# A change to a kernel

A Trainium2 kernel in raw Bass. Each change is traced through the code before it is run; then its result is given, and at the end why.

## The inputs

From the reference program:

~~~python
D_MODEL = 1024
BATCH = 1
SEQ = 256
DEPTH = 2
DEC_BATCH = 8
DEC_SEQ = 1
PAST_LEN = 2048
PAGE_SIZE = 128
RWKV_HEADS = 8
RWKV_HEAD_DIM = 64
RWKV_WIDTH = RWKV_HEADS * RWKV_HEAD_DIM
DECAY_LORA = 64
ICLR_LORA = 64
GATE_LORA = 128
GN_EPS = 64e-5
MLA_HEADS = 8
QK_NOPE_DIM = 64
QK_ROPE_DIM = 32
V_HEAD_DIM = 64
MLA_WIDTH = MLA_HEADS * V_HEAD_DIM
Q_LORA = 256
KV_LORA = 128
ROPE_THETA = 10000.0
MLA_SCALE = (QK_NOPE_DIM + QK_ROPE_DIM) ** -0.5
Q_BLOCK = 128
RWKV_PROJ = 3 * RWKV_WIDTH + DECAY_LORA + ICLR_LORA + GATE_LORA
MLA_PROJ = Q_LORA + KV_LORA + QK_ROPE_DIM
IN_PROJ = RWKV_PROJ + MLA_PROJ
MIX_WIDTH = RWKV_WIDTH + MLA_WIDTH
N_MEM = 256
MEM_HEADS = 4
MEM_HEAD_DIM = D_MODEL // MEM_HEADS
D_FF = 2816
RMS_EPS = 1e-6
kernel_name = 'hymba_rwkv7_mla_macaron_step'
~~~

The reference program's inputs, by name, type and shape:

~~~text
x_prompt: float32 [1, 256, 1024]
x_sample: float32 [8, 1, 1024]
cache_ckv: float32 [2, 160, 128, 128]
cache_krope: float32 [2, 160, 128, 32]
state_wkv: float32 [2, 8, 8, 64, 64]
state_shift: float32 [2, 8, 1792]
cache_mem_k: float32 [2, 8, 256, 4, 256]
cache_mem_v: float32 [2, 8, 256, 4, 256]
page_table: int32 [8, 16]
mem_prompt: float32 [1, 256, 1024]
norm_ffn1: float32 [2, 1024]
ffn1_w_gate: float32 [2, 1024, 2816]
ffn1_w_up: float32 [2, 1024, 2816]
ffn1_w_down: float32 [2, 2816, 1024]
norm_mix: float32 [2, 1024]
w_in: float32 [2, 1024, 2208]
shift_mu: float32 [2, 1792]
rwkv_w0: float32 [2, 512]
rwkv_w_up: float32 [2, 64, 512]
rwkv_a0: float32 [2, 512]
rwkv_a_up: float32 [2, 64, 512]
rwkv_g_up: float32 [2, 128, 512]
rwkv_k_k: float32 [2, 512]
rwkv_k_a: float32 [2, 512]
rwkv_r_k: float32 [2, 8, 64]
rwkv_gn_w: float32 [2, 512]
rwkv_gn_b: float32 [2, 512]
mla_q_norm: float32 [2, 256]
mla_w_uq: float32 [2, 256, 768]
mla_kv_norm: float32 [2, 128]
mla_w_uk: float32 [2, 128, 8, 64]
mla_w_uv: float32 [2, 128, 8, 64]
w_out: float32 [2, 1024, 1024]
norm_cross: float32 [2, 1024]
norm_mem: float32 [2, 1024]
mem_w_q: float32 [2, 1024, 1024]
mem_w_k: float32 [2, 1024, 1024]
mem_w_v: float32 [2, 1024, 1024]
mem_w_o: float32 [2, 1024, 1024]
norm_ffn2: float32 [2, 1024]
ffn2_w_gate: float32 [2, 1024, 2816]
ffn2_w_up: float32 [2, 1024, 2816]
ffn2_w_down: float32 [2, 2816, 1024]
norm_final: float32 [1024]
~~~

## The kernel

This version passes the check below. Parts that the changes do not touch are left out, as marked.

~~~python
from contextlib import ExitStack
import numpy as np
import concourse.bass as bass
from concourse import mybir
ALU = mybir.AluOpType
ACT = mybir.ActivationFunctionType
AX = mybir.AxisListType
F32 = mybir.dt.float32
I32 = mybir.dt.int32
P = 128
DEPTH, D, SEQ, NS = 2, 1024, 256, 8
NT = SEQ + NS
KD = D // P
FF = 2816
KF = FF // P
HT = NT // 2
KH = KD // 2
PAIRS = KD // 2
PARTS = (4, 4, 3)
NU, NC3 = KF, 3 * PAIRS
# ... lines 21 to 29 left out
CHUNK = 64
LEVELS = 6
MH, MD, NM = 4, 256, 256
MLA_SCALE = (NOPE + ROPE) ** -0.5
MEM_SCALE = MD ** -0.5
# ... lines 35 to 37 left out
VEC = {}
# ... lines 39 to 42 left out
NV = sum(t for _, t in VEC.values())
# ... lines 44 to 48 left out
NC_ = sum(t for _, t in CON.values())
# ... lines 50 to 66 left out
UNITS = [(0, 0, 4), (0, 4, 4)] + [(1, h, 2) for h in range(0, H, 2)]
class Signal:
    def __init__(self, name, sem, total, where, unit):
        self.name, self.sem, self.unit, self.where = name, sem, unit, where
        self.base, self.per = total
        self.count = {"before": 0, "layer": 0, "after": 0}
    def by(self, instruction, times=1):
        instruction.then_inc(self.sem, self.unit)
        self.count[self.where["phase"]] += times
    def grant(self, engine):
        engine.sem_inc(self.sem, self.unit)
        self.count["before"] += 1
    def at(self, k):
        phase = self.where["phase"]
        if phase == "before":
            return self.sem, self.unit * k
        if phase == "after":
            return self.sem, self.unit * (self.base + DEPTH * self.per + k)
        return self.sem, self.where["layer"] * (self.unit * self.per) + (k + self.base) * self.unit
class Milestone:
    def __init__(self, shared, places):
        self.shared, self.known, self.places = shared, places, []
    def by(self, instruction):
        self.shared.by(instruction)
        self.places.append(self.shared.count["layer"])
    def at(self, k):
        places = self.places if len(self.places) >= k else self.known
        return self.shared.at(places[k - 1] if places else 1)
# ... lines 95 to 105 left out
class Chain:
    def __init__(self, engine, done):
        self.engine, self.done = engine, done
    def __call__(self, instruction, signal=None):
        signal = signal or self.done
        signal.by(instruction)
        events = len(signal.places) if isinstance(signal, Milestone) else signal.count[signal.where["phase"]]
        self.engine.wait_ge(*signal.at(events))
class Region:
    def __init__(self, tensor, start, end):
        self.tensor, self.at, self.end = tensor, start, end
# ... lines 117 to 126 left out
def build(nc, t, totals):
    ctx = ExitStack()
    where = {"phase": "before", "layer": 0}
    signals, milestones = {}, {}
    def signal(name):
        if name in MILESTONE_OF:
            if name not in milestones:
                milestones[name] = Milestone(signal(MILESTONE_OF[name]), totals.get(name, []))
            return milestones[name]
        if name not in signals:
            unit = 16 if "loaded" in name or "spread" in name or "stored" in name else 1
            signals[name] = Signal(name, ctx.enter_context(nc.semaphore(name)), totals.get(name, (0, 0)), where, unit)
        return signals[name]
    def sbuf(name, shape, dtype=F32):
        return ctx.enter_context(nc.sbuf_tensor(name, shape, dtype))
    with ctx:
        ctx.enter_context(nc.allow_non_contiguous_dma("small strided pieces"))
        bank = [ctx.enter_context(nc.psum_tensor(f"bank{i}", [P, 512], F32)) for i in range(8)]
        con = sbuf("con", [P, NC_])
        vectors = sbuf("vectors", [P, DEPTH * NV + KD])
        vec = sbuf("vec", [P, NV])
        ones = sbuf("ones", [P, P])
        xT = sbuf("xT", [P, KD, NT])
        hT = sbuf("hT", [P, KD, NT])
        sq = sbuf("sq", [P, KD, NT])
        rstd = sbuf("rstd", [P, NT])
        next_gain = sbuf("next_gain", [P, KD])
        ring_a = sbuf("ring_a", [P, 2, 2, KD, P])
# ... lines 155 to 158 left out
        spare = sbuf("spare", [P, 1])
        page_table = sbuf("page_table", [1, NS * JS], I32)
        ARENA = 25140
        arena = sbuf("arena", [P, ARENA])
# ... lines 163 to 168 left out
        def v(name, k=0):
            at, _ = VEC[name]
# ... lines 171 to 176 left out
        squares, mem_squares, mem_r = sq[:, 2, :], sq[:, 3, :], sq[:, 4, 0:NM]
        r = Region(arena, 0, ARENA)
        hidden = r.take(KF, NT)
        silu = r.take(2, NT)
        hidden_t = r.take(KF // 2, 4, HT)
        sums = [r.take(3, KH * P) for _ in range(2)]
# ... lines 183 to 209 left out
        h_t = r.take(4, KH, HT)
# ... lines 211 to 257 left out
        kk = r.take(NJ, NT)
# ... lines 259 to 261 left out
        S = r.take(32, HD)
# ... lines 263 to 273 left out
        gate, bonus = w1, small[:, 0:NJ * NT].rearrange("p (j t) -> p j t", j=NJ)
# ... lines 275 to 285 left out
        def load_page(engine, loaded, layer, b, j, at, times=1):
# ... lines 287 to 303 left out
        unit_slots = far_units + [ring_a[:, u].rearrange("p g k n -> p (g k n)") for u in range(2)]
        down_all = ring_b[:].rearrange("p u k n -> p (u k n)")
        down_at = [4 * P * sum(PARTS[:c]) for c in range(4)]
        down_slots = [down_all[:, down_at[c]:down_at[c + 1]] for c in range(3)]
        product = [(bank[3 * u], bank[3 * u + 1], bank[3 * u + 2]) for u in range(2)]
        scratch = sq[:, 3:KD, :].rearrange("p k n -> p (k n)")
        left = [scratch[:, 660 * u:660 * u + 2 * HT] for u in range(2)]
        right = [scratch[:, 660 * u + 2 * HT:660 * u + 660] for u in range(2)]
        first_product, crossed = scratch[:, 660:660 + HT], scratch[:, 660 + HT:660 + 3 * HT]
        def quarter(slot, i, j):
            n = slot.shape[1] // 4
            return slot[:, n * (2 * i + j):n * (2 * i + j) + n]
        def tile_of(part, k):
            return part[:, P * k:P * k + P]
        def halves(ap):
            return ap[:, 0:HT], ap[:, HT:NT]
# ... lines 320 to 328 left out
        def mm(out, lhsT, rhs, start=True, stop=True):
            return nc.tensor.matmul(out, lhsT, rhs, start=start, stop=stop)
# ... lines 331 to 333 left out
        def wait_apart(engine, *waits):
            for s, value in waits:
                engine.wait_ge(s, value)
            if engine.engine in kept:
                engine.reg_alu(kept[engine.engine], kept[engine.engine], 16 * 3, ALU.bitwise_and)
# ... lines 339 to 344 stand in the diff
        @block.sync
        def _(sp):
            where["phase"] = "before"
            loaded = signal("inputs_loaded")
# ... lines 349 to 357 stand in the diff
                with sp.Fori(0, NU // 4) as i:
                    for n in range(4):
                        sp.wait_ge(*signal("unit_used").at(NU * f - 1 + 4 * i + n))
                        signal(f"unit_loaded{n}").by(sp.dma_start(
                            unit_slots[n], gu[layer, 4 * i + n + 2].rearrange("p g k n -> p (g k n)")), NU // 4)
                sp.wait_ge(loaded.sem, 16 * 3)
                for m in range(PAIRS):
                    for n in range(3):
                        sp.wait_ge(*signal("part_used").at(NC3 * f + max(0, 3 * (m - 1) + n + 1)))
# ... lines 367 to 378 left out
            def blocks(layer):
                for n in range(C_BLOCKS):
                    if n == C_OUT:
                        for b in range(2, NS):
                            sp.wait_ge(*(signal("pv_ready").at(b - 3) if b > 3 else signal("proj_ready").at(18)))
                            sp.sem_inc(signal("record_free").sem, 1)
                            _, numbers = nc.values_load_multi_w_load_instructions(
# ... lines 386 to 389 left out
                        sp.wait_ge(*signal("pv_ready").at(7))
                        sp.sem_inc(signal("record_free").sem, 1)
                    if n != C_EARLY:
                        m, slot, _ = place(n)
                        sp.wait_ge(*(used(m - C_SLOTS) if m >= C_SLOTS else signal("cross_ready").at(0)))
                        signal(f"block_loaded{slot}").by(
                            sp.dma_start(ring_c[:, slot], t["blocks"][layer, n]))
                    if n == C_OUT + 1:
                        sp.wait_ge(*signal("operands_ready").at(2))
                        for b in range(2):
                            signal(f"mem_k_loaded{b}").by(
                                sp.dma_start(mem_slot(b), t["mem_k"][layer, b].rearrange("p a b -> p (a b)")))
            where["phase"] = "layer"
            with sp.Fori(0, DEPTH) as layer:
                where["layer"] = layer
# ... lines 405 to 410 stand in the diff
                sp.wait_ge(*signal(name).at(done))
                signal("y_stored").by(sp.dma_start(t["y"][:, a:b, :], hT[:, a:b, :]))
            sp.wait_ge(*signal("y_stored").at(3))
        @block.gpsimd
        def _(pool):
# ... lines 416 to 421 stand in the diff
                where["layer"] = layer
                wait_apart(pool, signal("mix_added").at(0),
                           signal("cross_added").at(0))
                wait_apart(pool, signal("unit_used").at(3))
# ... lines 426 to 433 left out
                for b in range(2, NS):
# ... lines 435 to 437 left out
                    _, numbers = nc.values_load_multi_w_load_instructions(
# ... lines 439 to 463 left out
                wait_apart(pool, (signal("constants_loaded").sem, 16))
# ... lines 465 to 509 left out
            for k in range(5, KD):
                signal("final_share").by(nc.gpsimd.tensor_tensor(hT[:, k, :], hT[:, k, :], rstd[:], ALU.mult))
        @block.tensor
# ... lines 513 to 518 stand in the diff
            def ffn(f):
                def multiply(out, weights, operands, start=True, stop=True, ready=None):
                    for k, rhs in enumerate(operands):
                        for name, at in (ready or {}).get(k, ()):
                            pe.wait_ge(*signal(name).at(at))
                        last = nc.tensor.matmul(out, tile_of(weights, k), rhs, start=start and k == 0,
                                                stop=stop and k == len(operands) - 1, skip_group_check=True)
                    return last
                def h_half(j, half):
# ... lines 528 to 570 stand in the diff
                    d = 3 * m + c
                    s3, s2, s4 = (sums[(e + c) % 2][:, kind, 0:PARTS[c] * P] for kind in range(3))
                    first, last = c == 0, c == 2
# ... lines 574 to 578 left out
                    pe.wait_ge(*signal(f"down_loaded{c}").at(PAIRS * f + m + 1))
                    pe.wait_ge(*signal("hidden_ready").at(NU * f + 2 * (qs[-1] + 1)))
                    multiply(x[:, 0:HT], quarter(w, 0, 0), h(0, 0), first, last)
                    pe.wait_ge(*signal("part_sums_begun").at(NC3 * f + d + 1))
                    multiply(y[:, 0:HT], quarter(w, 1, 0), ht(0), first, last)
                    multiply(x[:, HT:2 * HT], quarter(w, 0, 1), h(1, 0), False, last)
                    pe.wait_ge(*signal("part_sums_ready").at(NC3 * f + d + 1))
                    multiply(x[:, 2 * HT:3 * HT], s2, ht(2), False, last)
# ... lines 587 to 601 stand in the diff
                        if e:
                            pe.wait_ge(*signal("unit_read").at(NU * f + NU))
                        pe.wait_ge(*signal("pair_read").at(PAIRS * f + 2 * i + e - 1))
                        for c in range(3):
                            part(2 * i + e, e, c, PAIRS // 2)
            def block_of(n):
# ... lines 608 to 610 left out
                _, slot, k = place(n)
                pe.wait_ge(*signal(f"block_loaded{slot}").at(k))
                return ring_c[:, slot, :]
            def project(first, tile, n, rhs, ready, width=NT, h=None):
# ... lines 615 to 618 left out
                for k in range(KD):
                    if h is not None and tile == 0:
                        pe.wait_ge(*signal("h_ready").at(h + k + 1))
# ... lines 622 to 624 left out
            def gate(n):
# ... lines 626 to 642 left out
            def mixing():
                pe.wait_ge(signal("constants_loaded").sem, 16)
                pe.wait_ge(*signal("pair_read").at(PAIRS - 1))
                w = block_of(C_IN).rearrange("p (u k n) -> p u k n", u=2, k=KD)
                for ks in (range(0, 6), range(6, KD)):
                    for n in range(2):
                        for k in ks:
                            if n == 0:
                                pe.wait_ge(*signal("h_ready").at(k + 1))
                            last = nc.tensor.matmul(bank[n][:, 0:NT], w[:, n, k, :], hT[:, k, :], start=k == 0,
# ... lines 653 to 660 stand in the diff
                    project(C_IN, n, n % 4, hT, "proj_ready")
                    if n == 5:
                        pe.wait_ge(*signal("mla_sq_ready").at(2))
# ... lines 664 to 719 left out
            def attention():
                def prompt_scores(u):
                    qt, h0, nh = UNITS[u]
# ... lines 723 to 737 left out
                def prompt_values(u):
# ... lines 739 to 745 left out
                    else:
                        two = rhs.rearrange("p (h k q) -> p h k q", h=2, k=2)
# ... lines 748 to 1066 left out
            def cross():
                for n in range(KD):
                    if n >= 4:
                        pe.wait_ge(*signal("mq_out").at(n - 3))
                    if n == 5:
                        pe.wait_ge(*signal("squares_added").at(2 * KD))
                        sum_squares(memory=True)
                    project(C_Q, n, n % 4, hx, "mq_ready", h=KD)
                    if n == 0:
                        pe.wait_ge(*signal("squares_added").at(KD))
# ... lines 1077 to 1172 left out
                for n in range(KD):
                    if n >= 4:
                        pe.wait_ge(*signal("cross_added").at(n - 3))
# ... lines 1176 to 1186 left out
                rwkv()
                mix_out()
                cross()
                ffn(1)
# ... lines 1191 to 1197 stand in the diff
            def run(out, in_, func=ACT.Copy, done=None, **more):
                chain(nc.scalar.activation(out, in_, func, **more), signal(done) if done else None)
            def root(ap):
                k = signal("root_ready").count[where["phase"]] + 1
                act.wait_ge(*signal("inverse_ready").at(k))
                run(ap, ap, ACT.Sqrt, "root_ready")
            def root_of_norm(width=NT):
                run(spare[:, 0:1], spare[:, 0:1], ACT.Sqrt)
                root(rstd[:, 0:width])
            def ffn(f):
                def copies(u, n, which, times=1):
                    a, c, bd = product[u]
                    for k, out, in_ in ((1, left[u][:, 0:HT], a[:, 0:HT]), (2, right[u][:, 2 * HT:3 * HT], c[:, 0:HT]),
                                        (3, left[u][:, HT:2 * HT], a[:, 0:HT]), (4, right[u][:, 0:2 * HT], bd[:, 0:2 * HT])):
                        if k in which:
                            act.wait_ge(*signal(f"product{k}_ready").at(NU * f + n + 1))
                            signal(f"copied{k}").by(nc.scalar.activation(out, in_, ACT.Copy), times)
# ... lines 1215 to 1234 stand in the diff
                    ACT.Square, "mla_sq_ready")
                run(sq[:, QT, :], ckv, ACT.Square, "mla_sq_ready")
                root(mla_r[:, 0, :])
                root(mla_r[:, 1, :])
# ... lines 1239 to 1276 left out
                def latents(u):
                    qt, h0, nh = UNITS[u]
# ... lines 1279 to 1294 left out
                def gate_rows(first):
                    act.wait_ge(*signal("gate_up").at(first // 2 + 1))
# ... lines 1297 to 1330 left out
            def rwkv():
# ... lines 1332 to 1334 left out
                def tokens(first, n):
                    for e in range(first, first + n):
                        act.wait_ge(*signal("tok_turned").at(e + 1))
                        if e < 8:
                            T, kind, b = turns[e]
# ... lines 1340 to 1376 left out
            def cross():
                root_of_norm()
                root(mem_r)
                def rows(n):
                    return m_rows[:, 2 * n:2 * n + 2, :].rearrange("p b m -> p (b m)")
                def exponentials(u):
                    act.wait_ge(*signal("m_max_ready").at(u + 1))
                    for i in range(2):
                        cols = slice(i * NM, i * NM + NM)
                        run(m_prob[:, u, cols], bank[SCORE_BANKS[u]][:, cols], ACT.Exp, "m_exp_ready" if i else None,
                            scale=MEM_SCALE, bias=m_st[:, 2 + u, i:i + 1], accum_out=m_st[:, 6, 2 * u + i:2 * u + i + 1])
# ... lines 1388 to 1418 left out
                for k in range(KD):
                    act.wait_ge(*signal("mo_ready").at(k + 1))
                    run(o[:, k, 0:SEQ], bank[SCORE_BANKS[k % 4]][:, 0:SEQ], done="mo_out")
                    if k >= 4:
                        n = k - 4
                        act.wait_ge(*signal("mo_turned").at(n + 1))
                        for b in range(2):
                            run(o[:, :, SEQ + 2 * n + b].rearrange("p (h t) -> p t h", t=2),
                                bank[(2, 3, 6, 7)[n]][:, 256 * b:256 * b + 256].rearrange(
# ... lines 1428 to 1438 stand in the diff
                where["layer"] = layer
                ffn(0)
                root_of_norm()
# ... lines 1442 to 1448 left out
        def _(dve):
# ... lines 1450 to 1452 left out
            def tt(out, a, b, op, done=None):
                chain(nc.vector.tensor_tensor(out, a, b, op), out_of(done))
# ... lines 1455 to 1469 left out
            def over(ap, *shape):
                return ap.rearrange("p (o n) -> p o n", o=1).broadcast_to(list(shape))
# ... lines 1472 to 1479 left out
            def stats(n, out, width=NT, into=6):
                dve.wait_ge(*signal("sumsq_ready").at(n))
                ts(out, bank[into][:, 0:width], 1.0 / D, ALU.mult, RMS_EPS, ALU.add)
                root_of_inverse(out)
            def add_square(src, into, part):
# ... lines 1485 to 1550 stand in the diff
                    dve.wait_ge(*signal("first_copied").at(PAIRS * f + m + 1))
                    tt(y[:, 0:NT].rearrange("p (a t) -> p a t", a=2), over(first_product, P, 2, HT),
                       one[:, HT:3 * HT].rearrange("p (a t) -> p a t", a=2), ALU.add)
                    tt(crossed.rearrange("p (a t) -> p a t", a=2), over(y[:, HT:NT], P, 2, HT),
                       two[:, 0:2 * HT].rearrange("p (a t) -> p a t", a=2), ALU.add)
                    tt(y[:, HT:3 * HT], crossed, three[:, 0:2 * HT], ALU.add)
                    tt(y[:, 3 * HT:4 * HT], crossed[:, HT:2 * HT], two[:, 0:HT], ALU.add, "pair_read")
# ... lines 1558 to 1602 stand in the diff
                add_pair(PAIRS - 1)
            def mixing():
                dve.wait_ge(signal("constants_loaded").sem, 16)
# ... lines 1606 to 1655 left out
                def sums(j):
# ... lines 1657 to 1672 left out
                for g in range(4):
                    rows = slice(32 * g, 32 * g + 32)
# ... lines 1675 to 1677 left out
                def row_maxima(u):
                    qt, _, nh = UNITS[u]
# ... lines 1680 to 1691 left out
                def normalise(u):
                    qt, _, nh = UNITS[u]
# ... lines 1694 to 1826 left out
            def rwkv():
# ... lines 1828 to 1861 left out
                def begin(T):
                    dve.wait_ge(*signal("at_ready").at(T + 1))
                    for o in range(2):
                        tt(X[T][:, NJ * o:NJ * o + NJ, :], bank[4 * T + 2 + o][:, 0:256].rearrange("p (j n) -> p j n", j=NJ),
                           over(c("neg0"), P, NJ, CHUNK), ALU.mult, "at_out" if o else None)
                    tt(X[T], X[T], over(c("eye"), P, H, CHUNK), ALU.add, "x_out")
# ... lines 1868 to 1894 left out
                for n in range(4):
                    T, cc = n // 2, n % 2
                    rows = slice(CHUNK * cc, CHUNK * cc + CHUNK)
# ... lines 1898 to 1933 left out
            def cross():
# ... lines 1935 to 1937 left out
                for n in range(KD):
# ... lines 1939 to 1943 left out
                    if n == 4:
                        dve.wait_ge(*signal("sumsq_ready").at(4))
# ... lines 1946 to 1980 left out
                clear(squares)
                for n in range(KD):
                    dve.wait_ge(*signal("cross_ready").at(n + 1))
# ... lines 1984 to 1992 stand in the diff
            chain(nc.vector.memset(ones[:], 1.0), signal("ones_ready"))
            dve.wait_ge(*signal("inputs_loaded").at(3))
# ... lines 1995 to 2026 stand in the diff
            where["phase"] = "after"
            stats(1, rstd[:])
            for k in range(KD):
# ... lines 2030 to 2033 left out
def lay_out_constants():
    con = np.zeros((P, NC_), np.float32)
    def put(name, a):
        at, n = CON[name]
# ... lines 2038 to 2071 left out
def kernel(**inputs):
# ... lines 2073 to 2076 left out
    def cols(w, n):
        _, k, m = w.shape
        return w.reshape(L, k // P, P, m // n, n).transpose(0, 3, 2, 1, 4)
    def rows(v):
        return v.reshape(L, -1, P).transpose(0, 2, 1)
    arrays = {"constants": lay_out_constants()}
    for f in ("ffn1", "ffn2"):
        arrays[f"{f}_gu"] = np.stack([cols(a[f"{f}_w_gate"], P), cols(a[f"{f}_w_up"], P)], 3)
        down = cols(a[f"{f}_w_down"], P).reshape(L, PAIRS, 2, P, KF // 2, 2, P).transpose(0, 1, 3, 2, 5, 4, 6)
# ... lines 2086 to 2091 stand in the diff
                          + [w_in[:, :, j * P:j * P + P] for j in MIXED], 2)
    def pairs(w):
        t = cols(w, P)
        return t.reshape(L, t.shape[1] // 2, 2, P, KD, P).transpose(0, 1, 3, 2, 4, 5).reshape(L, -1, P, 2 * D)
# ... lines 2096 to 2118 left out
    arrays = {k: np.ascontiguousarray(v) for k, v in arrays.items()}
# ... lines 2120 to 2123 left out
    for _ in range(2):
# ... lines 2125 to 2141 left out
    return tuple(np.ascontiguousarray(o) for o in out)
~~~

## The check

Each version is built for the chip and then run in the instruction-level simulator with its race detector on. The run must end, and the outputs must be finite and agree with the reference within bounds. A version can fail by a data race, a semaphore race, a deadlock, NaN or inf, wrong values, a read of memory that it has not written, or a refusal by the build. The simulator fills memory that was never written with NaN and refuses most reads of bytes that still belong to an earlier tile.

## Change 1, to the kernel above

~~~diff
--- before.py
+++ after.py
@@ -339,6 +339,10 @@
         def keep_register(engine):
             kept[engine.engine] = engine.alloc_register("kept")
             engine.reg_mov(kept[engine.engine], 16 * 3)
+        def stage(engine, layer, name):
+            again = engine.alloc_register(name)
+            engine.reg_alu(again, layer, 0, ALU.add)
+            where["layer"] = engine.snap(again, min_val=0, max_val=DEPTH - 1)
         def use_register(engine):
             engine.wait_ge(signal("inputs_loaded").sem, engine.snap(kept[engine.engine]))
         block = ctx.enter_context(nc.Block())
@@ -349,9 +353,10 @@
             loaded.by(sp.dma_start(vectors[:], t["vectors"]))
             loaded.by(sp.dma_start(xT[:], t["x"]))
             loaded.by(sp.dma_start(page_table[:], t["page_table"]))
+            signal("unit_loaded2").by(sp.dma_start(unit_slots[2], t["ffn1_gu"][0, 0].rearrange("p g k n -> p (g k n)")))
             def ffn(f, layer):
                 gu, down = t[f"ffn{f + 1}_gu"], t[f"ffn{f + 1}_down"]
-                for n in range(2):
+                for n in range(1 - f, 2):
                     sp.wait_ge(*signal("unit_used").at(NU * f))
                     signal(f"unit_loaded{2 + n}").by(sp.dma_start(
                         unit_slots[2 + n], gu[layer, n].rearrange("p g k n -> p (g k n)")))
@@ -405,6 +410,9 @@
                 ffn(0, layer)
                 blocks(layer)
                 ffn(1, layer)
+                sp.wait_ge(*signal("unit_used").at(2 * NU))
+                signal("unit_loaded2").by(sp.dma_start(
+                    unit_slots[2], t["ffn1_gu"][layer, NU].rearrange("p g k n -> p (g k n)")))
             sp.sem_inc(signal("record_free").sem, 1)
             where["phase"] = "after"
             for name, done, a, b in (("final_ready", 3, 0, 3), ("final_share", 3, 5, 8), ("final_ready", 5, 3, 5)):
@@ -416,6 +424,9 @@
             chain = Chain(pool, signal("pool_step"))
             stored = signal("stored")
             where["phase"] = "before"
+            pool.wait_ge(*signal("unit_loaded2").at(1))
+            pool.wait_ge(*signal("product1_ready").at(1))
+            signal("constants_loaded").by(pool.dma_start(con[:], t["constants"]))
             where["phase"] = "layer"
             keep_register(pool)
             with pool.Fori(0, DEPTH) as layer:
@@ -513,6 +524,10 @@
         def _(pe):
             def sum_squares(into=6, memory=False):
                 signal("sumsq_ready").by(mm(bank[into][:, 0:NT], ones[:], mem_squares if memory else squares))
+            def sum_rows(into=6):
+                for n, rows in enumerate((squares, sq[:, 0, :], sq[:, 1, :])):
+                    last = mm(bank[into][:, 0:NT], ones[:], rows, n == 0, n == 2)
+                signal("sumsq_ready").by(last)
             def keep_warm(times, n=7):
                 for _ in range(times):
                     mm(bank[n][:, 0:NT], ones[:], con[:, 0:NT])
@@ -528,43 +543,67 @@
                     return [halves(hT[:, KH * j + k, :])[half] for k in range(KH)]
                 def h_sum(kind):
                     return [h_t[:, kind, k, :] for k in range(KH)]
-                def unit(slot, u, n, loads, times=1, first=False):
+                def unit(slot, u, n, loads, times=1):
                     a, c, bd = product[u]
                     w = unit_slots[slot]
                     s3, s2, s4 = (sums[u][:, kind, :] for kind in range(3))
-                    h0, t0 = 24 if f else 0, KD if f else 0
-                    pe.wait_ge(*signal(f"unit_loaded{slot}").at(loads))
-                    if not first:
-                        pe.wait_ge(*signal("unit_read").at(NU * f + n - 1))
-                    signal("product1_ready").by(multiply(a[:, 0:HT], quarter(w, 0, 0), h_half(0, 0),
-                                         ready={k: [("h_ready", h0 + k + 1 - KD)] for k in range(KH)} if first == 1 else None),
-                                times)
-                    pe.wait_ge(*signal("unit_sums_begun").at(NU * f + n + 1))
-                    if first == 1 and f:
+                    at = NU * f + n + 1
+                    def p1(ready=None):
+                        pe.wait_ge(*signal(f"unit_loaded{slot}").at(loads))
+                        signal("product1_ready").by(multiply(a[:, 0:HT], quarter(w, 0, 0), h_half(0, 0), ready=ready), times)
+                    def p5(ready=None):
+                        pe.wait_ge(*signal("unit_sums_begun").at(at - 1))
+                        signal("product2_ready").by(multiply(c[:, 0:HT], quarter(w, 1, 0), h_sum(0), ready=ready), times)
+                    def p2(ready=None):
+                        multiply(bd[:, 0:HT], quarter(w, 0, 1), h_half(1, 0), ready=ready)
+                    def p6():
+                        pe.wait_ge(*signal("unit_sums_ready").at(at - 1))
+                        pe.wait_ge(*signal("copied1").at(at))
+                        signal("product3_ready").by(multiply(a[:, 0:HT], s2, h_sum(2), start=False), times)
+                    def p4():
+                        signal("product4_ready").by(multiply(bd[:, HT:NT], quarter(w, 1, 1), h_sum(3)), times)
+                    def p3():
+                        pe.wait_ge(*signal("copied2").at(at))
+                        signal("product5_ready").by(multiply(c[:, 0:HT], s4, h_half(1, 1), start=False), times)
+                    def p7():
+                        pe.wait_ge(*signal("copied3").at(at))
+                        signal("unit_used").by(multiply(a[:, 0:HT], s3, h_sum(1), start=False), times)
+                    return p1, p5, p2, p6, p4, p3, p7
+                def begin():
+                    h0, t0 = 24 if f else 0, 4 if f else 0
+                    one = unit(2, 0, 0, (NU // 4 + 1) * f)
+                    two = unit(3, 1, 1, (NU // 4 + 1) * f + 1)
+                    if f:
+                        pe.wait_ge(*signal("cross_added").at(5))
+                    else:
+                        pe.wait_ge(*signal("pair_read").at(-1))
+                    p1, p5, p2, p6, p4, p3, p7 = one
+                    p1({k: [("h_ready", h0 + k + 1 - KD)] for k in range(KH)})
+                    if f:
                         pe.wait_ge(*signal("cross_added").at(6))
-                    signal("product2_ready").by(multiply(c[:, 0:HT], quarter(w, 1, 0), h_sum(0),
-                                         ready={k: [("t_ready", t0 + k + 1 - KD)] for k in range(KH)} if first == 1 else None),
-                                times)
-                    if first == 1:
-                        for k in range(KH, KD):
-                            pe.wait_ge(*signal("h_ready").at(h0 + k + 1 - KD))
-                    last = multiply(bd[:, 0:HT], quarter(w, 0, 1), h_half(1, 0))
-                    if first == 1:
-                        for k in range(KH, KD):
-                            pe.wait_ge(*signal("t_ready").at(t0 + k + 1 - KD))
-                    pe.wait_ge(*signal("unit_sums_ready").at(NU * f + n + 1))
-                    pe.wait_ge(*signal("copied2").at(NU * f + n + 1))
-                    signal("product3_ready").by(multiply(a[:, 0:HT], s2, h_sum(2), start=False), times)
-                    if first == 1:
-                        if f:
-                            pe.wait_ge(*signal("squares_added").at(3 * KD))
-                        else:
-                            pe.wait_ge(*signal("part_added").at(0))
+                    p5({k: [("t_ready", t0 + k // 2 + 1 - 4)] for k in (0, 2)})
+                    if f:
+                        pe.wait_ge(*signal("cross_added").at(8))
+                    else:
+                        pe.wait_ge(*signal("pair_read").at(0))
+                    two[0]()
+                    p2({k: [("h_ready", h0 + KH + k + 1 - KD)] for k in range(KH)})
+                    pe.wait_ge(*signal("unit_sums_ready").at(NU * f))
+                    p3()
+                    if f:
+                        pe.wait_ge(*signal("squares_added").at(3 * KD))
                         sum_squares()
-                    signal("product4_ready").by(multiply(bd[:, HT:NT], quarter(w, 1, 1), h_sum(3)), times)
-                    signal("product5_ready").by(multiply(c[:, 0:HT], s4, h_half(1, 1), start=False), times)
-                    pe.wait_ge(*signal("copied3").at(NU * f + n + 1))
-                    signal("unit_used").by(multiply(a[:, 0:HT], s3, h_sum(1), start=False), times)
+                    else:
+                        pe.wait_ge(*signal("part_added").at(0))
+                        pe.wait_ge(*signal("last_squared").at(0))
+                        sum_rows()
+                    for k in range(2):
+                        pe.wait_ge(*signal("t_ready").at(t0 + k - 1))
+                    p6()
+                    p4()
+                    p7()
+                    for product_of in two[1:]:
+                        product_of()
                 def part(m, e, c, times):
                     x, y, z = product[e]
                     w = down_slots[c]
@@ -587,15 +626,13 @@
                     multiply(y[:, HT:2 * HT], s3, ht(1), False, last)
                     multiply(z[:, 0:HT], s4, h(1, 1), first, last)
                     signal("part_used").by(multiply(z[:, HT:2 * HT], quarter(w, 1, 1), ht(3), False, last), times)
-                if f:
-                    pe.wait_ge(*signal("cross_added").at(5))
-                else:
-                    pe.wait_ge(*signal("pair_read").at(-1))
-                for n in range(2):
-                    unit(2 + n, n, n, (NU // 4 + 1) * f + 1, first=n + 1)
+                begin()
                 with pe.Fori(0, NU // 4) as i:
                     for n in range(4):
-                        unit(n, n % 2, 4 * i + n + 2, (NU // 4 + n // 2) * f + i + 1 + n // 2, NU // 4)
+                        pe.wait_ge(*signal("unit_read").at(NU * f + 4 * i + n + 1))
+                        for product_of in unit(n, n % 2, 4 * i + n + 2,
+                                               (NU // 4 + n // 2) * f + i + 1, NU // 4):
+                            product_of()
                 wait_apart(pe, signal("unit_read").at(NU * f + NU - 1))
                 with pe.Fori(0, PAIRS // 2) as i:
                     for e in range(2):
@@ -653,8 +690,9 @@
                                                     stop=k == KD - 1, skip_group_check=True)
                         if ks.stop == KD:
                             signal("proj_ready").by(last)
-                pe.wait_ge(*signal("part_added").at(PAIRS))
-                sum_squares()
+                pe.wait_ge(*signal("part_added").at(PAIRS - 1))
+                pe.wait_ge(*signal("last_squared").at(1))
+                sum_rows()
                 for n in range(2, 18):
                     if n >= 4:
                         pe.wait_ge(*signal("proj_out").at(n - 3))
@@ -1191,7 +1229,8 @@
             use_register(pe)
             where["phase"] = "after"
             pe.wait_ge(*signal("part_added").at(0))
-            sum_squares()
+            pe.wait_ge(*signal("last_squared").at(0))
+            sum_rows()
         @block.scalar
         def _(act):
             chain = Chain(act, signal("act_step"))
@@ -1215,20 +1254,27 @@
                 def gated(u, n, times=1):
                     act.wait_ge(*signal("gate_scaled").at(NU * f + n + 1))
                     signal("silu_ready").by(nc.scalar.activation(silu[:, u, :], silu[:, u, :], ACT.Silu), times)
-                copies(0, 0, (1, 2))
-                root_of_norm()
-                copies(0, 0, (3, 4))
+                run(spare[:, 0:1], spare[:, 0:1], ACT.Sqrt)
+                copies(0, 0, (1, 2, 3, 4))
+                root(rstd[:, 0:NT])
+                run(spare[:, 0:1], spare[:, 0:1], ACT.Silu)
+                copies(1, 1, (1,))
                 gated(0, 0)
-                copies(1, 1, (1, 2, 3, 4))
-                gated(1, 1)
+                copies(1, 1, (2, 3, 4))
+                wait_apart(act, signal("product4_ready").at(NU * f + 2))
                 with act.Fori(0, NU // 4) as i:
                     for n in range(4):
-                        copies(n % 2, 4 * i + n + 2, (1, 2, 3, 4), NU // 4)
-                        gated(n % 2, 4 * i + n + 2, NU // 4)
+                        copies(n % 2, 4 * i + n + 2, (1,), NU // 4)
+                        gated((n + 1) % 2, 4 * i + n + 1, NU // 4)
+                        copies(n % 2, 4 * i + n + 2, (2, 3, 4), NU // 4)
+                gated(1, NU - 1)
                 for m in range(PAIRS):
                     act.wait_ge(*signal("part_used").at(NC3 * f + 3 * m + 3))
                     act.wait_ge(*signal("pair_read").at(PAIRS * f + m))
                     signal("first_copied").by(nc.scalar.activation(first_product, product[m % 2][0][:, 0:HT], ACT.Copy))
+                act.wait_ge(*signal("last_added").at(f + 1))
+                signal("last_squared").by(nc.scalar.activation(
+                    sq[:, 0:2, :].rearrange("p a n -> p (a n)"), xT[:, KD - 2:KD, :].rearrange("p a n -> p (a n)"), ACT.Square))
             def mixing():
                 act.wait_ge(*signal("proj_out").at(3))
                 run(sq[:, 0:QT, :].rearrange("p a b -> p (a b)"), cq.rearrange("p a b -> p (a b)"),
@@ -1428,11 +1474,11 @@
                                     "p (t h x) -> p t h x", t=2, h=MH)[:, :, :, 0], done="mo_out" if b else None)
             where["phase"] = "before"
             act.wait_ge(*signal("inputs_loaded").at(3))
+            for k in range(KH, KD):
+                run(hT[:, k, :], xT[:, k, :], ACT.Copy, "h_scaled", scale=vectors[:, k:k + 1])
             run(sq[:].rearrange("p k n -> p (k n)"), xT[:].rearrange("p k n -> p (k n)"), ACT.Square, "x_squared")
             act.wait_ge(*signal("ones_ready").at(1))
             run(spare[:], ones[:, 0:1])
-            act.wait_ge(*signal("unit_loaded2").at(1))
-            signal("constants_loaded").by(act.dma_start(con[:], t["constants"]))
             act.wait_ge(*signal("part_added").at(1))
             where["phase"] = "layer"
             with act.Fori(0, DEPTH) as layer:
@@ -1485,66 +1531,62 @@
                 n = src.shape[-1]
                 tt(sq[:, part, 0:n], src, src, ALU.mult)
                 tt(into[:, 0:n], into[:, 0:n], sq[:, part, 0:n], ALU.add, "squares_added")
-            class Looped:
-                def __init__(self, per=0, i=0, times=1):
-                    self.base, self.per, self.i, self.times, self.n = signal("dve_step").count["layer"], per, i, times, 0
-                def __call__(self, out, x, y, op, done=None, at=None):
-                    self.n += done is None
-                    signal(done or "dve_step").by(nc.vector.tensor_tensor(out, x, y, op), self.times)
-                    dve.wait_ge(*(signal(done).at(at) if done else
-                                  signal("dve_step").at(self.base + self.per * self.i + self.n)))
-            def weight_sums(w, s, what, at, run):
+            def weight_sums(w, s, what):
                 s3, s2, s4 = s
-                run(s3, quarter(w, 0, 0), quarter(w, 1, 0), ALU.subtract)
-                run(quarter(w, 1, 0), quarter(w, 1, 0), quarter(w, 1, 1), ALU.add, f"{what}_sums_begun", at)
-                run(s2, quarter(w, 1, 0), quarter(w, 0, 0), ALU.subtract)
-                run(s4, quarter(w, 0, 1), s2, ALU.subtract, f"{what}_sums_ready", at)
-            def unit_sums(f, n, slot, u, loads, run):
-                dve.wait_ge(*signal(f"unit_loaded{slot}").at(loads))
+                tt(s3, quarter(w, 0, 0), quarter(w, 1, 0), ALU.subtract)
+                tt(quarter(w, 1, 0), quarter(w, 1, 0), quarter(w, 1, 1), ALU.add, f"{what}_sums_begun")
+                tt(s2, quarter(w, 1, 0), quarter(w, 0, 0), ALU.subtract)
+                tt(s4, quarter(w, 0, 1), s2, ALU.subtract, f"{what}_sums_ready")
+            def unit_sums(f, n):
+                slot, u = (n + 2) % 4, n % 2
+                loads = (NU // 4 + 1) * f + (n + 2) // 4 if slot > 1 else NU // 4 * f + (n + 2) // 4
+                dve.wait_ge(*signal(f"unit_loaded{slot}").at(loads + (slot == 3)))
                 dve.wait_ge(*signal("unit_used").at(NU * f + n - 1))
-                weight_sums(unit_slots[slot], [sums[u][:, kind, :] for kind in range(3)], "unit", NU * f + n + 1, run)
-            def token_sums(k, what, of, done):
-                kk = k % KH
-                lo, hi = halves(what[:, k, :])
-                t1, t3, t2, t4 = (of[:, kind, kk, :] for kind in range(4))
-                if k < KH:
+                weight_sums(unit_slots[slot], [sums[u][:, kind, :] for kind in range(3)], "unit")
+            def token_sums(m, what, of, done):
+                ks = slice(2 * (m % 2), 2 * (m % 2) + 2)
+                lo, hi = what[:, 2 * m:2 * m + 2, 0:HT], what[:, 2 * m:2 * m + 2, HT:NT]
+                t1, t3, t2, t4 = (of[:, kind, ks, :] for kind in range(4))
+                if m < 2:
                     tt(t1, hi, lo, ALU.subtract, done)
                 else:
-                    tt(t3, hi, what[:, kk, HT:NT], ALU.subtract)
+                    tt(t3, hi, what[:, ks, HT:NT], ALU.subtract)
                     tt(t2, hi, t1, ALU.subtract)
                     tt(t4, lo, t2, ALU.subtract, done)
             def ffn(f, gain):
-                def part_sums(d, run):
+                def part_sums(d):
                     c = d % 3
                     if d < 2:
                         dve.wait_ge(*signal("unit_used").at(NU * f + NU - 1 + d))
                     else:
                         dve.wait_ge(*signal("part_used").at(NC3 * f + d - 1))
                     dve.wait_ge(*signal(f"down_loaded{c}").at(PAIRS * f + d // 3 + 1))
-                    weight_sums(down_slots[c], [sums[d % 2][:, kind, 0:PARTS[c] * P] for kind in range(3)],
-                                "part", NC3 * f + d + 1, run)
-                def joined(u, n, q, run):
+                    weight_sums(down_slots[c], [sums[d % 2][:, kind, 0:PARTS[c] * P] for kind in range(3)], "part")
+                def joined(n):
+                    u, q = n % 2, n // 2
                     a, c, bd = product[u]
                     at = NU * f + n + 1
-                    gate, up = silu[:, u, :], hidden[:, 2 * q + u, :]
+                    gate, up = silu[:, u, :], hidden[:, n, :]
                     dve.wait_ge(*signal("copied4").at(at))
-                    run(gate[:, 0:HT], left[u][:, 0:HT], right[u][:, 0:HT], ALU.add)
+                    tt(gate[:, 0:HT], left[u][:, 0:HT], right[u][:, 0:HT], ALU.add)
                     dve.wait_ge(*signal("product5_ready").at(at))
-                    run(gate[:, HT:NT], left[u][:, HT:NT], c[:, 0:HT], ALU.add)
-                    run(gate, gate, rstd[:], ALU.mult, "gate_scaled", at)
+                    tt(gate[:, HT:NT], left[u][:, HT:NT], c[:, 0:HT], ALU.add)
+                    tt(gate, gate, rstd[:], ALU.mult, "gate_scaled")
                     dve.wait_ge(*signal("unit_used").at(at))
-                    run(up.rearrange("p (a t) -> p a t", a=2), right[u][:, HT:3 * HT].rearrange("p (a t) -> p a t", a=2),
-                        over(a[:, 0:HT], P, 2, HT), ALU.add, "unit_read", at)
+                    tt(up.rearrange("p (a t) -> p a t", a=2), right[u][:, HT:3 * HT].rearrange("p (a t) -> p a t", a=2),
+                       over(a[:, 0:HT], P, 2, HT), ALU.add, "unit_read")
                     dve.wait_ge(*signal("silu_ready").at(at))
-                    run(up, up, gate, ALU.mult)
+                    tt(up, up, gate, ALU.mult)
                     lo, hi = halves(up)
-                    t1, t3, t2, t4 = (hidden_t[:, q, kind, :] for kind in range(4))
+                    t1, t4 = hidden_t[:, q, 0, :], hidden_t[:, q, 3, :]
                     if u == 0:
-                        run(t1, hi, lo, ALU.subtract, "hidden_ready", at)
+                        tt(t1, hi, lo, ALU.subtract, "hidden_ready")
                     else:
-                        run(t3, hi, hidden[:, 2 * q, HT:NT], ALU.subtract)
-                        run(t2, hi, t1, ALU.subtract)
-                        run(t4, lo, t2, ALU.subtract, "hidden_ready", at)
+                        start = 2 * q * NT + HT
+                        apart = KF * NT + 2 * NT + 4 * q * HT - start
+                        both = arena[:, start:start + 2 * apart].rearrange("p (a n) -> p a n", a=2)[:, :, 0:HT]
+                        tt(hidden_t[:, q, 1:3, :], over(hi, P, 2, HT), both, ALU.subtract)
+                        tt(t4, lo, hidden_t[:, q, 2, :], ALU.subtract, "hidden_ready")
                 y = sq[:, 0:2, :].rearrange("p a n -> p (a n)")
                 def join_pair(m):
                     one, two, three = product[m % 2]
@@ -1558,45 +1600,39 @@
                 def add_pair(m):
                     rows = y.rearrange("p (a n) -> p a n", a=2)
                     stt(rows, rows, 0.5, over(rstd[:], P, 2, NT), ALU.mult, ALU.mult)
-                    tt(xT[:, 2 * m:2 * m + 2, :], xT[:, 2 * m:2 * m + 2, :], rows, ALU.add)
+                    tt(xT[:, 2 * m:2 * m + 2, :], xT[:, 2 * m:2 * m + 2, :], rows, ALU.add,
+                       "last_added" if m == PAIRS - 1 else None)
                     for n in (2 * m, 2 * m + 1):
                         ts(hT[:, n, :], xT[:, n, :], gain(n), ALU.mult, done="h_ready")
-                    tt(rows, xT[:, 2 * m:2 * m + 2, :], xT[:, 2 * m:2 * m + 2, :], ALU.mult)
-                    tt(squares, squares, rows[:, 0, :], ALU.add)
-                    tt(squares, squares, rows[:, 1, :], ALU.add, "part_added")
+                    if m < PAIRS - 1:
+                        tt(rows, xT[:, 2 * m:2 * m + 2, :], xT[:, 2 * m:2 * m + 2, :], ALU.mult)
+                        tt(squares, squares, rows[:, 0, :], ALU.add)
+                        tt(squares, squares, rows[:, 1, :], ALU.add, "part_added")
                     if f:
-                        for n in (2 * m, 2 * m + 1):
-                            token_sums(n, hT, h_t, "t_ready")
-                plain = Looped()
-                if f == 0:
-                    unit_sums(f, 0, 2, 0, 1, plain)
+                        token_sums(m, hT, h_t, "t_ready")
+                unit_sums(f, 1)
                 rooted = signal("root_ready").at(signal("inverse_ready").count["layer"] + 1)
                 dve.wait_ge(*signal("sumsq_ready").at(4 * f + 1))
                 ts(rstd[:], bank[6][:, 0:NT], 1.0 / D, ALU.mult, RMS_EPS, ALU.add)
                 chain(nc.vector.reciprocal(rstd[:], rstd[:]), signal("inverse_ready"))
-                plain = Looped()
-                unit_sums(f, 1, 3, 1, (NU // 4 + 1) * f + 1, plain)
                 dve.wait_ge(*rooted)
-                joined(0, 0, 0, plain)
-                wait_apart(dve, signal("hidden_ready").at(NU * f + 1))
-                with dve.Fori(0, NU // 4) as i:
-                    looped = Looped(24, i, NU // 4)
-                    for n in range(4):
-                        unit_sums(f, 4 * i + n + 2, n, n % 2, (NU // 4 + n // 2) * f + i + 1 + n // 2, looped)
-                        joined((n + 1) % 2, 4 * i + n + 1, 2 * i + (n + 1) // 2, looped)
-                assert looped.n == looped.per
-                plain = Looped()
-                part_sums(0, plain)
-                joined(1, NU - 1, KF // 2 - 1, plain)
+                joined(0)
+                for n in range(2, NU):
+                    unit_sums(f, n)
+                    joined(n - 1)
+                part_sums(0)
+                joined(NU - 1)
                 clear(squares)
                 for d in range(NC3):
-                    plain = Looped()
                     m = d // 3 - 1
                     if d % 3 == 0 and d:
                         join_pair(m)
-                        plain = Looped()
                     if d < NC3 - 1:
-                        part_sums(d + 1, plain)
+                        part_sums(d + 1)
+                    elif f:
+                        dve.wait_ge(*signal("unit_loaded2").at(2 * (NU // 4 + 1)))
+                        dve.wait_ge(*signal("part_used").at(NC3 * f + d))
+                        weight_sums(unit_slots[2], [sums[0][:, kind, :] for kind in range(3)], "unit")
                     if d % 3 == 0 and d:
                         add_pair(m)
                 join_pair(PAIRS - 1)
@@ -1984,9 +2020,10 @@
                     tt(xT[:, n, :], xT[:, n, :], bank[n % 4][:, 0:NT], ALU.add, "cross_added")
                     ts(hT[:, n, :], xT[:, n, :], v("ffn2", n), ALU.mult, done="h_ready")
                     add_square(xT[:, n, :], squares, n % 2)
-                    token_sums(n, hT, h_t, "t_ready")
+                    if n % 2:
+                        token_sums(n // 2, hT, h_t, "t_ready")
                     if n == 6:
-                        unit_sums(1, 0, 2, 0, NU // 4 + 2, Looped())
+                        unit_sums(1, 0)
             where["phase"] = "before"
             for n in range(6):
                 clear(bank[n][:])
@@ -1995,32 +2032,43 @@
             keep_register(dve)
             for name in ['pair_read'] * 2 + ['mix_added', 'cross_added']:
                 signal(name).grant(dve)
-            for k in range(KD):
+            for k in range(KH):
                 ts(hT[:, k, :], xT[:, k, :], vectors[:, k:k + 1], ALU.mult, done="h_ready")
-                if k == KH - 1:
-                    tt(h_t[:, 0], hT[:, 0:KH, HT:NT], hT[:, 0:KH, 0:HT], ALU.subtract, "t_ready")
-                    for _ in range(KH - 1):
-                        signal("t_ready").grant(dve)
+            tt(h_t[:, 0], hT[:, 0:KH, HT:NT], hT[:, 0:KH, 0:HT], ALU.subtract, "t_ready")
+            signal("t_ready").grant(dve)
+            dve.wait_ge(*signal("unit_loaded2").at(1))
+            s3, s2, s4 = (sums[0][:, kind, :] for kind in range(3))
+            w = unit_slots[2]
+            tt(s3, quarter(w, 0, 0), quarter(w, 1, 0), ALU.subtract)
+            tt(quarter(w, 1, 0), quarter(w, 1, 0), quarter(w, 1, 1), ALU.add, "unit_sums_begun")
+            dve.wait_ge(*signal("h_scaled").at(KH))
+            for _ in range(KH):
+                signal("h_ready").grant(dve)
             tt(h_t[:, 1], hT[:, KH:KD, HT:NT], hT[:, 0:KH, HT:NT], ALU.subtract)
             tt(h_t[:, 2], hT[:, KH:KD, HT:NT], h_t[:, 0], ALU.subtract)
             tt(h_t[:, 3], hT[:, KH:KD, 0:HT], h_t[:, 2], ALU.subtract, "t_ready")
-            for _ in range(KH - 1):
-                signal("t_ready").grant(dve)
+            signal("t_ready").grant(dve)
+            tt(s2, quarter(w, 1, 0), quarter(w, 0, 0), ALU.subtract)
+            tt(s4, quarter(w, 0, 1), s2, ALU.subtract, "unit_sums_ready")
             dve.wait_ge(*signal("x_squared").at(1))
-            tt(sq[:, 4:6, :], sq[:, 4:6, :], sq[:, 6:8, :], ALU.add)
-            tt(sq[:, 0:2, :], sq[:, 0:2, :], sq[:, 2:4, :], ALU.add)
             tt(sq[:, 0:2, :], sq[:, 0:2, :], sq[:, 4:6, :], ALU.add)
-            tt(squares, sq[:, 0, :], sq[:, 1, :], ALU.add)
+            tt(sq[:, 2:4, :], sq[:, 2:4, :], sq[:, 6:8, :], ALU.add)
+            tt(squares, sq[:, 2, :], sq[:, 3, :], ALU.add)
             signal("part_added").grant(dve)
+            signal("last_squared").grant(dve)
             where["phase"] = "layer"
             with dve.Fori(0, DEPTH) as layer:
                 where["layer"] = layer
                 copy(vec[:], vectors[:, bass.ds(layer * NV, NV)])
                 copy(next_gain[:], vectors[:, bass.ds(layer * NV + NV, KD)])
                 ffn(0, lambda k: v("mix", k))
+                stage(dve, layer, "layer_mixing")
                 mixing()
+                stage(dve, layer, "layer_rwkv")
                 rwkv()
+                stage(dve, layer, "layer_cross")
                 cross()
+                stage(dve, layer, "layer_ffn2")
                 dve.wait_ge(*signal("stored").at(7))
                 ffn(1, lambda k: next_gain[:, k:k + 1])
             use_register(dve)
@@ -2086,6 +2134,7 @@
         ends = np.cumsum((0,) + PARTS)
         arrays[f"{f}_down"] = np.concatenate(
             [down[..., ends[c]:ends[c + 1], :].reshape(L, PAIRS, P, -1) for c in range(3)], 3)
+    arrays["ffn1_gu"] = np.concatenate([arrays["ffn1_gu"], np.roll(arrays["ffn1_gu"][:, 0:1], -1, 0)], 1)
     w_in = a["w_in"]
     q0 = RW * P
     w_in = np.concatenate([w_in[:, :, q0:q0 + QT * P + CL]] + [w_in[:, :, q0 + QT * P + CL:]] * 4
~~~

### Trace

1. Hunks in order.
- `stage`: copies the layer register and resnaps it into `where["layer"]`.
- SP before: one load of `unit_slots[2]`, on `unit_loaded2`. SP `ffn`: `range(1 - f, 2)`. SP layer end: another slot 2 load, from `[layer, NU]`.
- Pool: loads `con` after `unit_loaded2` and `product1_ready`.
- PE: `sum_rows` over `squares`, `sq[:,0]` and `sq[:,1]`; `unit` split into p1..p7; new `begin`; new `loads` formula in the `Fori`; mixing and the tail wait on `last_squared`.
- ACT: copies and Silu interleaved; `last_squared`; `h_scaled`.
- DVE: `Looped` removed, units unrolled in Python, `token_sums` by pairs, unit 0 sums made early, two-row `both` view, `last_added`, `stage` calls.
- Host: `ffn1_gu` gains a 23rd unit, the next layer's unit 0.

2. `unit_loaded2` counts. Before: 1, so base is 1. Per layer: five in the f=0 loop, one plus five in f=1, one at the end, 12 in all. `begin` asks `(NU // 4 + 1) * f`. For f=0 that is at(0), count 1. For f=1 it is at(6): five loop loads plus the direct one, with base 1, count 7. Both are exact. The early sums wait for at(12), count 13, the end-of-layer load. Slot 2 closes for units 0 and 22.

3. Slot 2 in the loop: `unit(n, n % 2, 4 * i + n + 2, (NU // 4 + n // 2) * f + i + 1, NU // 4)`. With n=2, f=0, i=0 this is unit 4, at(1), count 2: the preload and then unit 4. At i=4 it is at(5), count 6, unit 20. For f=1, i=0 it is at(7), count 8: 1+5+1+1. All exact. Slots 0 and 1 have no other loads: at(5f+i+1), exact.

4. Slot 3 in the loop: is the same formula right there? `unit_loaded3` has no increment in the printed before phase, and `begin` takes `(NU // 4 + 1) * f + 1`, that is at(1) for unit 1 with f=0, so the base is 0. In the loop, unit 5 (i=0, n=3) is the second load on that semaphore and needs at(2). The new formula gives (5+1)*0 + 0 + 1 = 1. The removed formula had `+ i + 1 + n // 2`, giving 2. Middle trip i=2: unit 13 needs 4 and waits for 3. Last trip i=4: unit 21 needs 6 and waits for 5. With f=1, i=0 unit 5 needs 8 and waits for 7, the value `begin` already used for unit 1. The wait is one load short every time.

5. Does DVE agree on the count? `dve.wait_ge(*signal(f"unit_loaded{slot}").at(loads + (slot == 3)))`: n=5 gives slot 3, loads 7//4=1, plus 1, so at(2). For n=1 it gives at(1). DVE therefore adds exactly the one that PE lacks, which confirms base 0.

6. Could another PE wait cover p1 of unit 5? p1 waits only on `unit_loaded3` and then reads `quarter(w, 0, 0)`. Before it stands `unit_read` at(NU*f+4): unit 3 joined. DVE runs `unit_sums(4)`, `joined(3)`, `unit_sums(5)`, so the `unit_read` of unit 3 comes before DVE waits for unit 5's load. The unit 4 waits (`unit_sums_ready` at(4), the copies) come from DVE and ACT work that does not depend on slot 3's load either. The first wait behind the load is p5's `unit_sums_begun` at(5), which follows p1.

7. Could SP's order cover it? SP waits `unit_used` at(2) and issues the DMA into `unit_slots[3]`. No PE wait before p1 needs that DMA to have ended. The slot 2 load of unit 4 was issued earlier on the same queue, and its completion says nothing of a later one. The Trainium skill's DMA page says only the full completion increment tells that data has landed. So the DMA writes `ring_a[:,1]` while p1 of unit 5 may read it, with nothing between them. Whether the bytes happen to land in time does not alter the lack of order.

8. `begin` for deadlock, f=0: h_ready base is 4 scaled plus 4 granted, 8; waits run 1..8. t_ready base is 4; waits are 1, 2, then 3, 4. `unit_sums_begun` and `unit_sums_ready` have base 1 and unit 0 asks at(0). p3 waits `copied2`, whose ACT copy needs only p5. Root needs `sum_rows`, which needs `part_added` and `last_squared`, each granted. ACT copies all of unit 0 before root, while p6 and p4 need no root. `joined(0)` then meets p7. No cycle appears.

9. Sums count per layer: 21, then 1 in cross, 21, and 1 early, 44. For f=1 unit 0, at(22) with base 1 is 23 = 1+21+1. Early sums write `sums[0]`, last used by part 10; `part_used` at(NC3*f+11) covers it.

10. `both`: for q=0 start is 132 and apart is 6336-132=6204, so the range ends at 12540. For q=10 it starts at 5412, apart is 6204 and it ends at 17820, below 25140. Rows are `hidden[:, 2q, HT:NT]` and t1, as t3 and t2 need. The operands are SBUF with legal strides.

11. Pool's constants load waits for the first `product1_ready`, which needs no constants, and PE mixing waits for `constants_loaded`. `last_squared` follows `last_added`, and `y` rows are not rewritten after it in that ffn. Left-out lines bear on neither.

12. Weighing: counts, views and handshakes close everywhere except slot 3 in the PE loop. There p1 of units 5, 9, 13, 17 and 21 reads with a wait one load short. The missing order holds on every schedule, beginning in layer 0, f=0. Wrong values would need late data; the race detector should object first. The forecast is a data race between the `unit_slots[3]` load and the first matmul of unit 5.

Verdict before the run: it fails with a data race (chance of passing: 4 in 100).

### Result

The version failed with a data race.

~~~text
RaceCondition: Single-core race (core 0)
READ(ring_a) without proper synchronization with prior op WRITE(ring_a) that updates unit_loaded3 to 32, but this READ only waited on unit_loaded3 >= 16. The prior op is SDMA packets on HWDGE queue of SP (qSPDynamicHW) engines 0,1,2,3,4,5,6,7,8,9,10,11,12,13,14,15 (#8 on engine 0).
Prior Instruction I-129 :  SP DMACopy out=[dt.float32@ring_a_set+2048:[[4096, 128], [1, 2048]], R64[SP_bcreg0_lo:SP_bcreg0_hi]] in=[dt.float32@in_ffn1_gu_set:R[SP_tmp_127][[2048, 128], [1, 2048]], R64[SP_bcreg0_lo:SP_bcreg0_hi]] queue=qSPDynamicHW mode=Copy oob_is_err=True cce_op=AluOpType.bypass single_packet=False ant_dge_precooked=True  update:S[unit_loaded3]+=16
Current Instruction I-2416 :  PE Matmult wait:S[unit_loaded3]>=R[PE_tmp_2413] out=[dt.float32@bank3_set:[[512, 128], [1, 132]]] in=[dt.float32@hT_set:[[2112, 128], [1, 132]], dt.float32@ring_a_set+2048:[[4096, 128], [1, 128]]] start_tensor_calc=True stop_tensor_calc=False tile_size=(128, 128) tile_position=(0, 0) 
~~~

## Trying a fix

Step 4 found this fault. `unit_loaded3 >= 16` is the loop's `at(1)` in trip 0, `n == 3`; 32 is unit 5's load into `ring_a_set+2048`, and the bank3 Matmult is its p1. Only slot 3 needs one load more, for both `f`.

~~~diff
--- before.py
+++ after.py
@@ -632,5 +632,5 @@
                         pe.wait_ge(*signal("unit_read").at(NU * f + 4 * i + n + 1))
                         for product_of in unit(n, n % 2, 4 * i + n + 2,
-                                               (NU // 4 + n // 2) * f + i + 1, NU // 4):
+                                               (NU // 4 + n // 2) * f + i + 1 + n // 3, NU // 4):
                             product_of()
                 wait_apart(pe, signal("unit_read").at(NU * f + NU - 1))
~~~

`n // 3` is 1 for slot 3 alone, so its loop waits become 2 to 6 for `f` 0 and 8 to 12 for `f` 1, the counts DVE uses. Slots 0 to 2 keep theirs. Each load waits only for the slot's earlier unit, so no cycle arises. The remaining risk is a second fault in the rewritten handshakes that this early race hid; steps 2, 3, 8 and 9 make that less likely. Chance of passing: 88 in 100.

The patched version passed the check.

The pass confirms the corrected slot 3 count and shows no further fault in the simulator; the version was not run on a chip. The patch cures the fault: PE now waits for exactly the load that p1 reads. It adds no wait to slots 0 to 2 and keeps the whole change, including the early load of `unit_slots[2]`. The try's "Each load waits only for the slot's earlier unit" is too narrow: SP issues its loads in order, so unit 5's load also stands behind the loads of units 2 to 4. Those wait for no later unit than unit 5's own load does, so there is still no cycle. The printed lines show no other place to mend.

## Why change 1 failed

The deciding rule, from the Trainium skill's DMA page, is that only the full completion increment shows that a DMA's data has landed. Before the change, `+ n // 2` counted the direct loads of slots 2 and 3 in both values of `f`. Slot 2's first load then became its base, while slot 3's stayed in the layer. A chip could multiply with unit 1's weights or a mixture (not run).

The trace in hindsight. The forecast before the run was right. Steps 4 to 7 decided it and hold: the count is one load short, and no other wait covers p1.

Step 8 says `copied2`'s "ACT copy needs only p5". That is false: `copies(0, 0, (1, 2, 3, 4))` first waits for `product1_ready`, then for `product2_ready`. Both precede p3 on PE, so no deadlock follows.

Step 11's "Left-out lines bear on neither" is a guess, since much of mixing is not printed. The patched version's pass settles, for the simulator only, the doubts on slot 2's counts, the early sums, `both` and the handshakes.

To carry over. When one of several ring slots has its first load moved out of a loop, recount each slot's semaphore base and per-trip need separately, and compare every consumer's wait count for the same load.
